# A change to a kernel

A Trainium2 kernel in raw Bass. Each change is traced through the code before it is run; then its result is given, and at the end why.

## The inputs

From the reference program:

~~~python
D_MODEL = 1024
BATCH = 1
SEQ = 256
DEPTH = 1
N_META = 16
EPS = 1e-6
BLOCK = 128
D_RNN = D_MODEL
RG_BLOCKS = 8
RG_BS = D_RNN // RG_BLOCKS
CONV_W = 4
RG_C = 8.0
MLA_HEADS = 16
Q_LORA = 384
KV_LORA = 256
QK_NOPE = 64
QK_ROPE = 32
V_DIM = 64
ROPE_BASE = 10000.0
PEER_HEADS = 8
PEER_NKEYS = 128
PEER_EXPERTS = PEER_NKEYS * PEER_NKEYS
PEER_QDIM = 256
PEER_TOPK = 16
IN_SIZES = (D_RNN, D_RNN, Q_LORA, KV_LORA, QK_ROPE, D_MODEL, D_MODEL)
IN_SPLITS = tuple(int(s) for s in np.cumsum(IN_SIZES)[:-1])
D_IN = int(sum(IN_SIZES))
DEPTH_2 = 2
N_A_LAYERS = DEPTH_2 // 2
N_B_LAYERS = DEPTH_2 - N_A_LAYERS
D_FF = ((8 * D_MODEL // 3) + 127) // 128 * 128
CONV_WIDTH = 31
HEAD_DIM = 128
N_HEADS = D_MODEL // HEAD_DIM
MOBA_BLOCK = 256
MOBA_TOPK = 3
Q_CHUNK = 32
RMS_EPS = 1e-6
LN_EPS = 1e-5
MACARON_WEIGHT = 0.5
NEG_INF = -1e30
_drawn_inputs = setup_inputs
def setup_inputs(seed=0):
    out = dict(first_inputs(seed))
    for name, value in second_inputs(seed + 1).items():
        if name != "x":
            out[name + "_2"] = value
    return out
def setup_inputs(seed=0):
    import zlib
    import numpy as np
    out = dict(_drawn_inputs(seed))
    spreads = {}
    factors = {'norm1_g': 3.36,
     'rg_ba': 8.0,
     'rg_bx': 6.246,
     'q_norm_g': 6.457,
     'kv_norm_g': 6.664,
     'final_g': 4.05,
     'ffn_norm_post_2': 3.606,
     'mix_norm_pre_2': 3.025,
     'mix_norm_post_2': 2.845,
     'conv_ln_b_2': 2.671,
     'kv_norm_2': 4.657,
     'norm2_g': 5.156,
     'conv_b_in_2': 4.89,
     'conv_b_dw_2': 3.556}
    for name, (base, spread) in spreads.items():
        noise = np.random.default_rng([zlib.crc32(name.encode()), seed]).standard_normal(out[name].shape)
        drawn = base * np.exp(spread * noise) if base else spread * noise
        out[name] = __import__('jax').numpy.asarray(drawn.astype(out[name].dtype))
    for name, factor in factors.items():
        out[name] = (out[name] * factor).astype(out[name].dtype)
    return out
~~~

## The kernel

This version passes the check below. Parts that the changes do not touch are left out, as marked.

~~~python
from contextlib import ExitStack
import numpy as np
import concourse.bass as bass
from concourse import mybir
ACT = mybir.ActivationFunctionType
ALU = mybir.AluOpType
AX = mybir.AxisListType
BF16 = mybir.dt.bfloat16
F32 = mybir.dt.float32
F32R = mybir.dt.float32r
I32 = mybir.dt.int32
U32 = mybir.dt.uint32
D = 1024
NC = D // 128
NMETA = 16
NX = 256
T = NMETA + NX
NFF = 22
HEADS1 = 16
NOPE, ROPE, VD = 64, 32, 64
HEADS2 = 8
PH, PK, NKEY = 8, 16, 128
CW, DWW = 4, 31
SLAB = 8
NRAW, NSPLIT = 3, 4
NPE = 3
LAG = 1
BIG = 1e30
PARAMS = (
# ... lines 30 to 35 left out
PCOL = {}
# ... lines 37 to 40 left out
NPAR = _n
def n_tiles():
    block1 = 8 * (2 + 1 + 3 + 8 + 8 + 8 + 8) + 16 + 3 * 16 + 2 * 8 + 2 * 8 + 3 * 64
    peer = 8 * 16 + 2 * 128 * 8
    block2 = 4 * (8 * 44 + 22 * 8) + 8 * 16 + 64 + 8 * 16 + 64 + 64
    return block1 + peer + block2
NSLAB = -(-n_tiles() // SLAB)
class Queue:
    def __init__(self, engine, sem):
        self.e, self.sem, self.n, self.seen = engine, sem, 0, {}
    def __call__(self, ins):
        ins.then_inc(self.sem, 1)
        self.n += 1
        return (self.sem, self.n)
    def last(self):
        return (self.sem, self.n)
    def wait(self, *tokens):
        for sem, value in tokens:
            if value > self.seen.get(id(sem), 0):
                self.seen[id(sem)] = value
                self.e.wait_ge(sem, value)
class Program:
    def __init__(self, nc, stream):
        self.nc, self.stream = nc, stream
        self.ctx = ExitStack()
        sem = lambda name: self.ctx.enter_context(nc.semaphore(name))
        self.sem = sem
        self.V = Queue(nc.vector, sem("s_dve"))
        self.A = Queue(nc.scalar, sem("s_act"))
        self.P = Queue(nc.tensor, sem("s_pe"))
        self.G = Queue(nc.gpsimd, sem("s_pool"))
        self.S = Queue(nc.sync, sem("s_sp"))
        self.order = []
        self.PS = self.ctx.enter_context(nc.psum_tensor("PS", [128, 8, 512], F32))
        self.free = [[] for _ in range(8)]
        self.cnt = 0
    def sb(self, name, shape, dt=F32, ctx=None, side="left"):
        return (ctx or self.ctx).enter_context(self.nc.sbuf_tensor(name, shape, dt, side=side))
    def load(self, dst, src, queue=None):
        sem = self.sem(f"s_ld{self.cnt}")
        self.cnt += 1
        (queue or self.S).e.dma_start(dst, src).then_inc(sem, 16)
        return (sem, 16)
    def fence(self):
        ends = [q.last() for q in (self.V, self.A, self.P, self.G)]
        for q in (self.V, self.A, self.G):
            q.wait(*ends)
    def bank(self, b):
        self.P.wait(*self.free[b])
        self.free[b] = []
        return self.PS[:, b, :]
    def ring_init(self):
        nc = self.nc
        self.raw = [self.sb(f"raw{i}", [128, SLAB * 128]) for i in range(NRAW)]
        self.whi = [self.sb(f"whi{i}", [128, SLAB * 128], F32R) for i in range(NSPLIT)]
        self.wlo = [self.sb(f"wlo{i}", [128, SLAB * 128], F32R) for i in range(NSPLIT)]
        self.s_raw = [self.sem(f"s_raw{i}") for i in range(NRAW)]
        self.hi_tok, self.lo_tok, self.used = {}, {}, {}
        self.pos, self.ready, self.lo_next = 0, 0, 0
    def fetch(self, s):
        if s >= NSLAB:
            return
        if s >= NRAW:
            self.S.wait(self.lo_tok[s - NRAW])
        self.S.e.dma_start(self.raw[s % NRAW][:, :], self.stream[s]).then_inc(self.s_raw[s % NRAW], 16)
    def landed(self, s):
        return (self.s_raw[s % NRAW], 16 * (s // NRAW + 1))
    def split_hi(self, s):
        self.A.wait(self.landed(s), *([self.used[s - NSPLIT]] if s >= NSPLIT else []))
        self.hi_tok[s] = self.A(self.nc.scalar.activation(self.whi[s % NSPLIT][:, :], self.raw[s % NRAW][:, :], ACT.Copy))
    def split_lo(self, s):
        hi, lo = self.whi[s % NSPLIT], self.wlo[s % NSPLIT]
        self.V.wait(self.landed(s), self.hi_tok[s], *([self.used[s - NSPLIT]] if s >= NSPLIT else []))
        self.lo_tok[s] = self.V(self.nc.vector.tensor_tensor(lo[:, :], self.raw[s % NRAW][:, :], hi[:, :].bitcast(F32),
                                                             ALU.subtract))
        self.fetch(s + NRAW)
# ... lines 117 to 130 left out
    def tile(self, name, k, c, n=1):
        self.refill()
        s, j = divmod(self.pos, SLAB)
        assert j + n <= SLAB
        for i in range(n):
            self.order.append((name, k, c + i))
        self.P.wait(self.lo_tok[s])
        self.pos += n
        cols = slice(j * 128, (j + n) * 128)
        return self.whi[s % NSPLIT][:, cols], self.wlo[s % NSPLIT][:, cols]
    def tile_end(self, ins):
        if self.pos % SLAB == 0:
            t = self.P(ins)
            self.used[self.pos // SLAB - 1] = t
            return t
        return None
    def mm(self, out, l, r, start, stop):
        return self.nc.tensor.matmul(out, l, r, start=start, stop=stop, skip_group_check=True)
    def mm3(self, out, l, r, start=True, stop=True):
        self.mm(out, l[0], r[0], start, False)
        self.mm(out, l[0], r[1], False, False)
        return self.mm(out, l[1], r[0], False, stop)
    def wmm(self, out, name, k, c, x, start, stop, want=False):
        w = self.tile(name, k, c)
        ins = self.mm3(out, w, x, start, stop)
        t = self.tile_end(ins)
        if want and t is None:
            t = self.P(ins)
        return t
    def act(self, out, in_, func, after=(), **kw):
        self.A.wait(*after)
        return self.A(self.nc.scalar.activation(out, in_, func, **kw))
    def tt(self, out, a, b, op, after=()):
        self.V.wait(*after)
        return self.V(self.nc.vector.tensor_tensor(out, a, b, op))
    def ts(self, out, a, s1, s2, op0, op1=None, after=()):
        self.V.wait(*after)
        if op1 is None:
            return self.V(self.nc.vector.tensor_scalar(out, a, s1, s2, op0))
        return self.V(self.nc.vector.tensor_scalar(out, a, s1, s2, op0, op1))
    def stt(self, out, a, s, b, op0, op1, after=()):
        self.V.wait(*after)
        return self.V(self.nc.vector.scalar_tensor_tensor(out, a, s, b, op0, op1))
    def lo(self, lo, src, hi, after=()):
        return self.tt(lo, src, hi.bitcast(F32), ALU.subtract, after)
    def colsum(self, b, blocks, n):
        return ColSum(self, b, blocks, n)
    def spread(self, b, col, blocks, after):
        t = None
        for i, (c0, n) in enumerate(blocks):
            t = self.ts(self.diag[i][0:n, 0:n], self.ident[0:n, 0:n], col[0:n, i:i + 1], None, ALU.mult,
                        after=after)
        ps = self.bank(b)
        self.P.wait(t)
        for i, (c0, n) in enumerate(blocks):
            ins = self.mm(ps[:, c0:c0 + n], self.ones[0:n, :], self.diag[i][0:n, 0:n], i == 0, True)
        return self.P(ins)
    def rstd(self, cs, dim, eps, b):
        self.rstd_col(cs, dim, eps)
        return self.spread(b, self.rcol, cs.blocks, [self.rcol_tok])
    def rstd_col(self, cs, dim, eps):
        t = cs.done()
        for c, n, i0 in cs.spans():
            ta = self.act(self.std[0:n, i0:i0 + c], cs.ps[0:n, i0:i0 + c], ACT.Sqrt, after=[t], scale=1.0 / dim,
                          bias=eps[0:n, :])
        self.free[cs.b] = [ta]
        for c, n, i0 in cs.spans():
            self.V.wait(ta)
            self.rcol_tok = self.V(self.nc.vector.reciprocal(self.rcol[0:n, i0:i0 + c], self.std[0:n, i0:i0 + c]))
    def scale_split(self, xs, gs, rb, tmps, his, los, after=()):
        toks, late = [], None
        for x, g, tmp, hi, lo in zip(xs, gs, tmps, his, los):
            t = self.stt(tmp, x, g, rb, ALU.mult, ALU.mult, after=after)
            th = self.act(hi, tmp, ACT.Copy, after=[t, *after])
            if late:
                toks.append(self.lo(*late))
            late = (lo, tmp, hi, [th])
        toks.append(self.lo(*late))
        return toks
class ColSum:
    def __init__(self, pr, b, blocks, n):
        self.pr, self.b, self.blocks, self.n, self.i = pr, b, blocks, n, 0
        self.ps = pr.bank(b)
    def add(self, x, after):
        pr = self.pr
        pr.P.wait(*after)
        for j, (c0, n) in enumerate(self.blocks):
            self.ins = pr.mm(self.ps[0:n, j:j + 1], x[:, c0:c0 + n], pr.ones[:, 0:1],
                             self.i == 0 and j == 0, self.i == self.n - 1)
        self.i += 1
    def done(self):
        assert self.i == self.n
        return self.pr.P(self.ins)
    def spans(self):
        out = []
        for j, (c0, n) in enumerate(self.blocks):
            if out and out[-1][1] == n:
                out[-1] = (out[-1][0] + 1, n, out[-1][2])
            else:
                out.append((1, n, j))
        return out
XB = [(0, 128), (128, 128)]
TB = [(0, 128), (128, 128), (256, 16)]
def build(nc, stream, params, consts, xt, mt, keys, out, stop=None):
    pr = Program(nc, stream)
    V, A, P, G, S = pr.V, pr.A, pr.P, pr.G, pr.S
    sb, act, tt, ts, stt, lo = pr.sb, pr.act, pr.tt, pr.ts, pr.stt, pr.lo
    vec = nc.vector
    H = sb("H", [128, NC, T])
# ... lines 240 to 242 left out
    pr.ones, pr.ident = ones[:, :], con[:, :]
    pr.diag = [sb(f"diag{i}", [128, 128])[:, :] for i in range(3)]
    pr.std = sb("std", [128, 4])[:, :]
    pr.rcol = sb("rcol", [128, 4])[:, :]
    eps6 = sb("eps6", [128, 1])[:, :]
    eps5 = sb("eps5", [128, 1])[:, :]
    half = sb("half", [128, 4 * NC])
    pr.ring_init()
    X = [H[:, c, NMETA:T] for c in range(NC)]
# ... lines 252 to 263 left out
    def finish():
        V.wait(*[q.last() for q in (V, A, P, G)])
        t = V(vec.memset(pr.std[:, 0:1], 0.0))
        S.wait(t)
        t = pr.load(out, H[:, :, NMETA:T])
        S.wait(t)
        return pr.order
# ... lines 271 to 279 left out
def block1(pr, env):
    nc, V, A, P, G, S = pr.nc, pr.V, pr.A, pr.P, pr.G, pr.S
    act, tt, ts, stt, lo = pr.act, pr.tt, pr.ts, pr.stt, pr.lo
    H, X, col, consts, eps6 = env["H"], env["X"], env["col"], env["consts"], env["eps6"]
    vec = nc.vector
    ctx = ExitStack()
    sb = lambda name, shape, dt=F32: pr.sb(name, shape, dt, ctx)
    nh, nl = sb("nh", [128, NC, T], F32R), sb("nl", [128, NC, T], F32R)
    R = sb("R", [128, NC, T])
    XR = sb("XR", [128, NC, CW - 1 + T])
    XC = sb("XC", [128, NC, T])
# ... lines 291 to 299 left out
    oh, ol = sb("oh", [128, NC, NX], F32R), sb("ol", [128, NC, NX], F32R)
# ... lines 301 to 330 left out
    pr.free[7] = [ntok[-1]]
# ... lines 332 to 361 left out
        t1 = act(ckv[:, m, :], banks[m][:, 0:T], ACT.Copy, after=[done[m]])
        t2 = act(R[:, m, :], banks[m][:, 0:T], ACT.Square, after=[done[m], ntok[-1]])
        pr.free[m] = [t2]
# ... lines 365 to 368 left out
    pr.free[2] = [t]
# ... lines 370 to 381 left out
    pr.free[7] = [kvtok[-1]]
    qsum = pr.colsum(6, XB, 3)
    for m in range(3):
        t1 = act(cq[:, m, :], banks[3 + m][:, 0:NX], ACT.Copy, after=[done[3 + m]])
        t2 = act(R[:, 2 + m, 0:NX], banks[3 + m][:, 0:NX], ACT.Square, after=[done[3 + m]])
# ... lines 387 to 392 left out
    pr.free[7] = [qtok[-1]]
# ... lines 394 to 402 left out
        ps = pr.bank(br)[:, 0:T]
        tr = pr.wmm(ps, "rg_wa", m, 0, xc, True, True, want=True)
        t = act(R[:, m, :], ps, ACT.Sigmoid, after=[tr, qtok[-1], kvtok[-1]], bias=col("ba", m))
        pr.free[br] = [t]
        gtok["r", m] = t
        ps = pr.bank(bi)[:, 0:T]
        ti = pr.wmm(ps, "rg_wx", m, 0, xc, True, True, want=True)
        gtok["pe", m] = ti
        wait = [ti] + ([gtok["ix", m - 2]] if m >= 2 else [])
        ti = act(isig[:, m % 2, :], ps, ACT.Sigmoid, after=wait, bias=col("bx", m))
        pr.free[bi] = [ti]
        gtok["ix", m] = tt(XC[:, m, :], XC[:, m, :], isig[:, m % 2, :], ALU.mult, after=[ti])
        gtok["t", m] = act(XR[:, m, 0:T], R[:, m, :], ACT.Tanh, after=[t, gtok["c", m]], scale=ls[:, 9, m:m + 1])
    for m in range(NC):
        ps = pr.bank(m % 2)[:, 0:T]
# ... lines 418 to 424 left out
        gtok["c", m] = t
        wait = [t] + ([gtok["pe", m - 2]] if m >= 2 else [])
        th = act(xch[:, m % 2, :], XC[:, m, :], ACT.Copy, after=wait)
        gtok["x", m] = lo(xcl[:, m % 2, :], XC[:, m, :], xch[:, m % 2, :], [th, *wait])
# ... lines 429 to 433 left out
    ps = {ig: pr.bank(n) for n, ig in enumerate(vb)}
    for k in range(2):
        for g in range(2):
            w = pr.tile("ukv_v", k, 4 * g, 4)
# ... lines 438 to 445 left out
        pr.free[b] = [t_v]
# ... lines 447 to 449 left out
        for _ in range(n):
# ... lines 451 to 463 left out
    def project_k(h):
        ps = pr.bank(3)[:, 0:T]
        for k in range(2):
            t = pr.wmm(ps, "ukv_k", k, h // 2, kvn[k], k == 0, k == 1, want=k == 1)
        for j in range(2):
            s = (h + j) % 4
            wait = [t, t_kr] + ([s_done[h + j - 4]] if h + j >= 4 else [])
            th = act(Kh[0:64, s, :], ps[64 * j:64 * j + 64, :], ACT.Copy, after=wait)
            ktok[h + j] = lo(Kl[0:64, s, :], ps[64 * j:64 * j + 64, :], Kh[0:64, s, :], [th, *wait])
        pr.free[3] = [ktok[h + 1]]
    def project_q(h):
        ps = pr.bank(2)[:, 0:NX]
        for k in range(3):
            if h == 0:
                P.wait(qtok[k])
            t = pr.wmm(ps, "uq", k, h, qn[k], k == 0, k == 2, want=k == 2)
        wait = [s_done[h - 2]] if h >= 2 else []
        t = tt(qs[:, h % 2, :], ps, qtab[:, :], ALU.mult, after=[t, t_qt, *([qtk[h - 2]] if h >= 2 else [])])
        pr.free[2] = [t]
        th = act(qh[:, h % 2, :], qs[:, h % 2, :], ACT.Copy, after=[t, *wait])
        qtk[h] = lo(ql[:, h % 2, :], qs[:, h % 2, :], qh[:, h % 2, :], [th, *wait])
    seg = [NX, T]
    ptok = {"PT": [], "o": None}
    def scores(h):
        P.wait(qtk[h], ktok[h])
        for i in range(2):
            n = seg[i]
            ps = pr.bank(4 + i)[:, 0:n]
            c = slice(128 * i, 128 * i + 128)
            ins = pr.mm3(ps, (qh[:, h % 2, c], ql[:, h % 2, c]), (Kh[:, h % 4, 0:n], Kl[:, h % 4, 0:n]))
            s_done[h, i] = P(ins)
        s_done[h] = s_done[h, 1]
# ... lines 496 to 520 left out
        wait = [t] + ([ptok["O", h - 1]] if h else [])
# ... lines 522 to 524 left out
        pr.free[6] = [c]
        d = lo(PTl[0:16, 512:640], b7[0:16, 256:384], PTh[0:16, 512:640], [b])
        ptok["PT", h] = d
        pr.free[7] = [d]
    def outputs(h):
        ps = pr.bank(7)
# ... lines 531 to 535 left out
        ins = pr.mm3(ps[:, 128:256], (Vh[0:16, 2, c], Vl[0:16, 2, c]), (PTh[0:16, 512:640], PTl[0:16, 512:640]),
                     False, True)
# ... lines 538 to 542 left out
        pr.free[7] = [ptok["o"]]
    def rnn(h):
        if h < NC:
            m = h
            ta = act(R[:, m, :], R[:, m, :], ACT.Exp, after=[gtok["t", m]], scale=ls[:, 8, m:m + 1])
            t = tt(isig[:, m % 2, :], R[:, m, :], R[:, m, :], ALU.mult, after=[ta, gtok["ix", NC - 1]])
            gtok["s"] = stt(XR[:, m, 0:T], isig[:, m % 2, :], 1.0, XR[:, m, 0:T], ALU.add, ALU.mult, after=[t])
        if h == NC - 1:
# ... lines 551 to 558 left out
    for h in range(HEADS1):
# ... lines 560 to 569 left out
        outputs(h)
    ends = [fill["tok"]]
    t_ga = act(gate[2][:, :, :], gate[2][:, :, :], ACT.Sigmoid, after=ends)
    t_gr = act(gate[1][:, :, :], gate[1][:, :, :], ACT.Sigmoid, after=ends)
    t_ge = act(gate[0][:, :, :], gate[0][:, :, :], ACT.Gelu_apprx_tanh, after=ends)
    last_n1 = P.last()
    P.wait(ptok["o"])
    for m in range(NC):
        b = m % 6
        ps = pr.bank(b)[:, 0:NX]
        for k in range(NC):
            t = pr.wmm(ps, "w_attn_out", k, m, (oh[:, k, :], ol[:, k, :]), k == 0, k == NC - 1, want=k == NC - 1)
        t = tt(gate[2][:, m, :], ps, gate[2][:, m, :], ALU.mult, after=[t, t_ga])
        pr.free[b] = [t]
        t = tt(gate[0][:, m, :], gate[0][:, m, :], XR[:, m, NMETA:T], ALU.mult, after=[t_ge, gtok["h"]])
        th = act(nh[:, m, 0:NX], gate[0][:, m, :], ACT.Copy, after=[t, last_n1])
        t_hr = lo(nl[:, m, 0:NX], gate[0][:, m, :], nh[:, m, 0:NX], [th])
    att_read = P.last()
    P.wait(t_hr)
    mtok = []
    for m in range(NC):
        b = (m + 2) % 6
        ps = pr.bank(b)[:, 0:NX]
        for k in range(NC):
            t = pr.wmm(ps, "w_rnn_out", k, m, (nh[:, k, 0:NX], nl[:, k, 0:NX]), k == 0, k == NC - 1, want=k == NC - 1)
        t = tt(gate[1][:, m, :], ps, gate[1][:, m, :], ALU.mult, after=[t, t_gr])
        pr.free[b] = [t]
        t = tt(gate[1][:, m, :], gate[1][:, m, :], gate[2][:, m, :], ALU.add, after=[t])
        th = act(oh[:, m, :], gate[1][:, m, :], ACT.Copy, after=[t, att_read])
        mtok.append(lo(ol[:, m, :], gate[1][:, m, :], oh[:, m, :], [th]))
    xt = []
    for m in range(NC):
        b = (m + 4) % 6
        ps = pr.bank(b)[:, 0:NX]
        for k in range(NC):
            P.wait(mtok[k])
            t = pr.wmm(ps, "w_out", k, m, (oh[:, k, :], ol[:, k, :]), k == 0, k == NC - 1, want=k == NC - 1)
        xt.append(tt(X[m], X[m], ps, ALU.add, after=[t]))
        pr.free[b] = [xt[-1]]
    pr.xtok = xt
    ctx.close()
    pr.fence()
def norm_x(pr, X, xtok, sq, gs, eps, dst, b_sum=6, b_r=7, after=()):
    cs = pr.colsum(b_sum, XB, NC)
    for c in range(NC):
        t = pr.act(sq[:, c, :], X[c], ACT.Square, after=[xtok[c], *after])
        cs.add(sq[:, c, :], [t])
    rt = pr.rstd(cs, D, eps, b_r)
    rb = pr.PS[:, b_r, 0:NX]
    out = []
    for g, (h, l, tmp) in zip(gs, dst):
        out.append(pr.scale_split(X, g, rb, [tmp[:, c, :] for c in range(NC)], [h[:, c, :] for c in range(NC)],
                                  [l[:, c, :] for c in range(NC)], after=[rt, *after]))
    pr.free[b_r] = [out[-1][-1]]
    return out
def peer(pr, env):
    nc, V, A, P, G, S = pr.nc, pr.V, pr.A, pr.P, pr.G, pr.S
    act, tt, ts, stt, lo = pr.act, pr.tt, pr.ts, pr.stt, pr.lo
    X, col, consts, eps6, keys = env["X"], env["col"], env["consts"], env["eps6"], env["keys"]
    vec = nc.vector
    NU = 2 * PH
    right = ExitStack()
    left = ExitStack()
    cact = pr.sb("act", [128, NKEY * NX], F32, right, side="right")
    n2ctx = ExitStack()
    nh = pr.sb("n2h", [128, NC, NX], F32R, n2ctx, side="right")
    nl = pr.sb("n2l", [128, NC, NX], F32R, n2ctx, side="right")
    SCR = 80
    at = [SCR * NX]
    def scr(n, dt=F32):
        a = cact[:, at[0]:at[0] + n]
        at[0] += n
        return a.bitcast(dt) if dt is not F32 else a
    sc = scr(2 * NU * NKEY).rearrange("p (a u n) -> p a u n", a=2, u=NU)
    t12 = scr(2 * NU * PK).rearrange("p (a u n) -> p a u n", a=2, u=NU)
    i12 = scr(2 * NU * PK, U32).rearrange("p (a u n) -> p a u n", a=2, u=NU)
    f12 = scr(2 * NU * PK).rearrange("p (a u n) -> p a u n", a=2, u=NU)
    cand = [scr(256) for _ in range(2)]
    cand2 = [scr(256) for _ in range(2)]
    rep = [scr(128) for _ in range(2)]
    top = scr(NU * PK).rearrange("p (u n) -> p u n", u=NU)
    sel = scr(NU * PK, U32).rearrange("p (u n) -> p u n", u=NU)
    sab = [scr(NU * PK, U32).rearrange("p (u n) -> p u n", u=NU) for _ in range(2)]
    fab = [scr(NU * PK).rearrange("p (u n) -> p u n", u=NU) for _ in range(2)]
    hot = scr(4 * PK * PK).rearrange("p (u j a) -> p u j a", u=4, j=PK)
    iab = [scr(NU * PK).rearrange("p (u n) -> p u n", u=NU) for _ in range(2)]
    gs = scr(NU * PK).rearrange("p (u n) -> p u n", u=NU)
    gsum = scr(NU)
    io128 = scr(NKEY)
    io16 = io128[:, 0:PK]
    kraw = scr(2 * NKEY).rearrange("p (a n) -> p a n", a=2)
    sqs = cact[:, 0:NC * NX].rearrange("p (c t) -> p c t", c=NC)
    assert at[0] <= NKEY * NX
    n2tok = norm_x(pr, X, pr.xtok, sqs, [[col("g2", c) for c in range(NC)]], eps6, [(nh, nl, sqs)])[0]
    n2 = [(nh[:, c, :], nl[:, c, :]) for c in range(NC)]
    wq = ExitStack()
    kh = pr.sb("kh", [128, 2, NKEY], F32R, wq)
    kl = pr.sb("kl", [128, 2, NKEY], F32R, wq)
    q2h = pr.sb("q2h", [128, 2, NX], F32R, wq)
    q2l = pr.sb("q2l", [128, 2, NX], F32R, wq)
# ... lines 670 to 672 left out
    t_key = lo(kl[:, :, :], kraw, kh[:, :, :], [t])
    io = pr.load(io128, consts["iota"], A)
    tok = {}
    jobs = []
    def stage1(a, m):
        us = [m, PH + m]
        t = {}
        for u in us:
            V.wait(tok["sc", a, m])
            t[u] = V(vec.max(t12[:, a, u, 0:8], sc[:, a, u, :]))
        for u in us:
            V.wait(t[u])
            V(vec.max_index(i12[:, a, u, 0:8], t12[:, a, u, 0:8], sc[:, a, u, :]))
        yield
        for j, u in enumerate(us):
            V.wait(tok.get(("rep", j), t[u]))
            t[u] = V(vec.match_replace(rep[j], t12[:, a, u, 0:8], sc[:, a, u, :], -3.0e38))
        for j, u in enumerate(us):
            V.wait(t[u])
            t[u] = V(vec.max(t12[:, a, u, 8:16], rep[j]))
        for j, u in enumerate(us):
            V.wait(t[u])
            tok["rep", j] = V(vec.max_index(i12[:, a, u, 8:16], t12[:, a, u, 8:16], rep[j]))
        yield
    def stage2():
        t_f = V(vec.tensor_copy(f12[:, :, :, :], i12[:, :, :, :]))
        yield
        for u0 in range(0, NU, 2):
            us = [u0, u0 + 1]
            t = {}
            for j, u in enumerate(us):
                c4 = cand[j].rearrange("p (a b) -> p a b", a=PK)
                t[j] = tt(c4, t12[:, 0, u, :].unsqueeze(2).broadcast_to([128, PK, PK]),
                          t12[:, 1, u, :].unsqueeze(1).broadcast_to([128, PK, PK]), ALU.add, after=[V.last()])
            for j, u in enumerate(us):
                V.wait(t[j])
                t[j] = V(vec.max(top[:, u, 0:8], cand[j]))
            yield
            for j, u in enumerate(us):
                V.wait(t[j])
                V(vec.max_index(sel[:, u, 0:8], top[:, u, 0:8], cand[j]))
            for j, u in enumerate(us):
                t[j] = V(vec.match_replace(cand2[j], top[:, u, 0:8], cand[j], -3.0e38))
            yield
            for j, u in enumerate(us):
                V.wait(t[j])
                t[j] = V(vec.max(top[:, u, 8:16], cand2[j]))
            for j, u in enumerate(us):
                V.wait(t[j])
                V(vec.max_index(sel[:, u, 8:16], top[:, u, 8:16], cand2[j]))
            yield
        t = tt(gs[:, :, :], top[:, :, :], top[:, :, 0:1].broadcast_to([128, NU, PK]), ALU.subtract, after=[V.last()])
        ta = act(gs[:, :, :], gs[:, :, :], ACT.Exp, after=[t])
        t1 = ts(sab[0][:, :, :], sel[:, :, :], 4, None, ALU.logical_shift_right)
        t2 = ts(sab[1][:, :, :], sel[:, :, :], 15, None, ALU.bitwise_and)
        V.wait(t2)
        for a in range(2):
            t = V(vec.tensor_copy(fab[a][:, :, :], sab[a][:, :, :]))
        yield
        V.wait(ta)
        t1 = V(vec.tensor_reduce(gsum, gs[:, :, :], AX.X, ALU.add))
        V.wait(t1)
        t1 = V(vec.reciprocal(gsum, gsum))
        tok["gs"] = tt(gs[:, :, :], gs[:, :, :], gsum.unsqueeze(2).broadcast_to([128, NU, PK]), ALU.mult, after=[t1])
        yield
        V.wait(t, t_f, io)
        sh = [128, 4, PK, PK]
        for a in range(2):
            for u in range(0, NU, 4):
                t = tt(hot[:, :, :, :], fab[a][:, u:u + 4, :].unsqueeze(3).broadcast_to(sh),
                       io16.unsqueeze(1).unsqueeze(1).broadcast_to(sh), ALU.is_equal, after=[V.last()])
                yield
                t = tt(hot[:, :, :, :], hot[:, :, :, :], f12[:, a, u:u + 4, :].unsqueeze(2).broadcast_to(sh), ALU.mult,
                       after=[t])
                yield
                V.wait(t)
                tok["i"] = V(vec.tensor_reduce(iab[a][:, u:u + 4, :], hot[:, :, :, :], AX.X, ALU.add))
                yield
    def background():
        for a, m in order_a:
            yield from stage1(a, m)
        V.wait(V.last())
        yield from stage2()
    order_a = [(a, m) for m in range(PH) for a in range(2)]
    bg = background()
    qt = {}
    P.wait(t_key)
    groups = [order_a[0:5]] + [[x] for x in order_a[5:]]
    def key_scores(i, a, m, bank):
        ps = pr.bank(bank)[:, 0:256]
        P.wait(qt[i])
        for blk in range(2):
            c = slice(128 * blk, 128 * blk + 128)
            ins = pr.mm3(ps[:, c], (q2h[:, i % 2, c], q2l[:, i % 2, c]), (kh[:, a, :], kl[:, a, :]))
        t = P(ins)
        qt["s", i] = t
        t = act(sc[:, a, m:NU:PH, :], ps.rearrange("p (b n) -> p b n", b=2), ACT.Copy, after=[t])
        pr.free[bank] = [t]
        tok["sc", a, m] = t
    i = 0
    for gi, grp in enumerate(groups):
        bs = [(i + j) % 5 for j in range(len(grp))]
        pss = [pr.bank(b)[:, 0:NX] for b in bs]
        done = []
        for k in range(NC):
            P.wait(n2tok[k])
            for (a, m), ps in zip(grp, pss):
                t = pr.wmm(ps, "wq", k, 2 * m + a, n2[k], k == 0, k == NC - 1, want=k == NC - 1)
                if k == NC - 1:
                    done.append(t)
        for (a, m), ps, t, b in zip(grp, pss, done, bs):
            wait = [t] + ([qt["s", i - 2]] if i >= 2 else [])
            th = act(q2h[:, i % 2, :], ps, ACT.Copy, after=wait)
            qt[i] = lo(q2l[:, i % 2, :], ps, q2h[:, i % 2, :], [th, *wait])
            pr.free[b] = [qt[i]]
            if i:
                key_scores(i - 1, *order_a[i - 1], 5 + (i - 1) % 3)
            i += 1
        if i > 6:
            next(bg)
            next(bg)
    key_scores(i - 1, *order_a[i - 1], 5 + (i - 1) % 3)
    wq_end = [q.last() for q in (V, A, P)]
    wq.close()
    iT = [pr.sb(f"iT{a}", [128, NX], BF16, left) for a in range(2)]
    gp = [pr.sb(f"gp{a}", [128, NX], BF16, left) for a in range(3)]
    iorep = pr.sb("iorep", [128, NKEY * 8], BF16, left)
    A.wait(*wq_end)
    V.wait(*wq_end)
    def gather_routes():
        V(vec.tensor_copy(iorep[:, :].rearrange("p (i t) -> p i t", t=8), io128.unsqueeze(2).broadcast_to([128, NKEY, 8])))
        P.wait(tok["i"], tok["gs"])
        for a, src in enumerate((iab[0], iab[1], gs)):
            ps = pr.bank(4 + a)
            for blk in range(2):
                t = P(nc.tensor.transpose(ps[:, 128 * blk:128 * blk + 128],
                                          src[:, PH * blk:PH * blk + PH, :].rearrange("p u n -> p (u n)"), pr.ident))
            if a < 2:
                t = act(iT[a][:, :], ps[:, 0:NX], ACT.Copy, after=[t])
            else:
                r = hot.rearrange("p u j a -> p (u j a)")
                V.wait(t, tok["i"])
                t = V(vec.tensor_copy(gp[0][:, :], ps[:, 0:NX]))
                t = tt(r[:, 0:NX], ps[:, 0:NX], gp[0][:, :], ALU.subtract, after=[t])
                pr.free[6] = [t]
                V.wait(t)
                t2 = V(vec.tensor_copy(gp[1][:, :], r[:, 0:NX]))
                t = tt(r[:, NX:2 * NX], r[:, 0:NX], gp[1][:, :], ALU.subtract, after=[t2])
                V.wait(t)
                t = V(vec.tensor_copy(gp[2][:, :], r[:, NX:2 * NX]))
            if a < 2:
                pr.free[4 + a] = [t]
            tok["T", a] = t
    state = {"bg": True}
    chunk = lambda e: cact[:, e * NX:(e + 1) * NX]
    for e in range(NKEY):
        if e == SCR:
            for _ in bg:
                pass
            gather_routes()
            A.wait(tok["T", 0], tok["T", 1], tok["T", 2])
        b = e % 4
        ps = pr.bank(b)[:, 0:NX]
        for k in range(NC):
            t = pr.wmm(ps, "uT", k, e, n2[k], k == 0, k == NC - 1, want=k == NC - 1)
        t = act(chunk(e), ps, ACT.Gelu_apprx_tanh, after=[t, *n2tok[-1:]])
        pr.free[b] = [t]
        tok["act"] = t
        if e < SCR:
            next(bg, None)
    u_end = P.last()
    n2ctx.close()
    cctx = ExitStack()
    TG = 8
    ohA = [pr.sb(f"ohA{i}", [128, NKEY, TG], BF16, cctx, side="right") for i in range(2)]
    ohB = [[pr.sb(f"ohB{i}{p}", [128, NKEY, TG], BF16, cctx, side="right") for p in range(3)] for i in range(1)] * 2
    oh1 = pr.sb("oh1", [128, NKEY, TG], BF16, cctx, side="right")
    V.wait(u_end, tok["act"])
    V.wait(tok["T", 0], tok["T", 1], tok["T", 2])
    io3 = iorep[:, :].rearrange("p (i t) -> p i t", t=TG)
    cview = cact[:, :].rearrange("p (i t) -> p t i", t=NX)
    used = {}
    shp = [128, NKEY, TG]
    for g in range(NX // TG):
        s = g % 2
        cols = slice(TG * g, TG * g + TG)
        bc = lambda x: x[:, cols].unsqueeze(1).broadcast_to(shp)
        if g >= 2:
            V.wait(used[g - 2])
        ta = tt(ohA[s][:, :, :], bc(iT[1]), io3, ALU.is_equal)
        t1 = tt(oh1[:, :, :], bc(iT[0]), io3, ALU.is_equal, after=[V.last()])
        V.wait(t1)
        if g >= 1:
            V.wait(used[g - 1])
        for p in range(3):
            t1 = tt(ohB[s][p][:, :, :], oh1[:, :, :], bc(gp[p]), ALU.mult)
        P.wait(ta, t1)
        for q in range(TG // 4):
            bk = 4 + (2 * g + q) % 4
            ps = pr.bank(bk)
            for j in range(4):
                x = 4 * q + j
                for p in range(3):
                    ins = pr.mm(ps[:, 128 * j:128 * j + 128], ohA[s][:, :, x], ohB[s][p][:, :, x], p == 0 and j == 0,
                                p == 2)
            t = P(ins)
            t0 = TG * g + 4 * q
            v = cview[:, t0:t0 + 4, :]
            t_c = tt(v, ps.rearrange("p (t i) -> p t i", t=4), v, ALU.mult, after=[t])
            pr.free[bk] = [t_c]
        used[g] = t
    c_end = [t_c, P.last()]
    cctx.close()
    left.close()
    vctx = ExitStack()
    NCF = 3
    ch = pr.sb("ch", [128, NCF, NX], F32R, vctx, side="right")
    cl = pr.sb("cl", [128, NCF, NX], F32R, vctx, side="right")
    A.wait(*c_end)
    V.wait(*c_end)
    pss = [pr.bank(b)[:, 0:NX] for b in range(NC)]
    vt, ct = {}, {}
    def split_coef(e):
        if e >= NKEY:
            return
        wait = [vt[e - NCF]] if e >= NCF else []
        th = act(ch[:, e % NCF, :], chunk(e), ACT.Copy, after=wait)
        ct[e] = lo(cl[:, e % NCF, :], chunk(e), ch[:, e % NCF, :], [th, *wait])
    for e in range(NCF):
        split_coef(e)
    for e in range(NKEY):
        P.wait(ct[e])
        for m in range(NC):
            t = pr.wmm(pss[m], "v", e, m, (ch[:, e % NCF, :], cl[:, e % NCF, :]), e == 0, e == NKEY - 1,
                       want=m == NC - 1 or e == NKEY - 1)
            if e == NKEY - 1:
                vt["out", m] = t
        vt[e] = t
        split_coef(e + NCF)
    pr.xtok = []
    for m in range(NC):
        t = tt(X[m], X[m], pss[m], ALU.add, after=[vt["out", m]])
        pr.free[m] = [t]
        pr.xtok.append(t)
    vctx.close()
    right.close()
    pr.fence()
class PreNorm:
    def __init__(self, pr, X, sq, sets, eps):
        self.pr, self.X, self.sq, self.sets, self.eps = pr, X, sq, sets, eps
        self.toks = [[] for _ in sets]
        self.sqt = []
    def chunk(self, c, xt):
        pr, X = self.pr, self.X
        for i, (g, hi, lo) in enumerate(self.sets[:1]):
            self.split(i, c, xt)
        self.sqt.append(pr.act(self.sq[:, c, :], X[c], ACT.Square, after=[xt]))
    def split(self, i, c, xt):
        pr, X = self.pr, self.X
        g, hi, lo = self.sets[i]
        th = pr.act(hi[:, c, :], X[c], ACT.Copy, after=[xt], scale=g[c])
        self.toks[i].append(pr.stt(lo[:, c, :], X[c], g[c], hi[:, c, :].bitcast(F32), ALU.mult, ALU.subtract, after=[th]))
    def sums(self):
        cs = self.pr.colsum(6, XB, NC)
        for c in range(NC):
            cs.add(self.sq[:, c, :], [self.sqt[c]])
        self.cs = cs
        self.pr.rstd_col(cs, D, self.eps)
    def spread(self, rbs):
        pr = self.pr
        t = pr.spread(7, pr.rcol, XB, [pr.rcol_tok])
        t = pr.act(rbs, pr.PS[:, 7, 0:NX], ACT.Copy, after=[t])
        pr.free[7] = [t]
        return t
def block2(pr, env, stop):
    nc, V, A, P, G, S = pr.nc, pr.V, pr.A, pr.P, pr.G, pr.S
    act, tt, ts, stt, lo = pr.act, pr.tt, pr.ts, pr.stt, pr.lo
    X, col, consts, eps6, eps5, half = env["X"], env["col"], env["consts"], env["eps6"], env["eps5"], env["half"]
    vec = nc.vector
    ctx = ExitStack()
    nh = pr.sb("bnh", [128, NC, NX], F32R, ctx)
    nl = pr.sb("bnl", [128, NC, NX], F32R, ctx)
    F = pr.sb("F", [128, NC, NX], F32, ctx)
    sq = pr.sb("bsq", [128, NC, NX], F32, ctx)
    rbs = pr.sb("rbs", [128, NX], F32, ctx)[:, :]
    n = [(nh[:, c, :], nl[:, c, :]) for c in range(NC)]
    gains = lambda name: [col(name, c) for c in range(NC)]
    halves = lambda i: [half[:, i * NC + c:i * NC + c + 1] for c in range(NC)]
    pre = lambda name: PreNorm(pr, X, sq, [(gains(name), nh, nl)], eps6)
    def groups(p, name, ms, x, bank0, nb, on_done, first=4):
        ms = list(ms)
        bank = lambda i: bank0 + i % nb
        pss = [pr.bank(bank(i))[:, 0:NX] for i in range(first)]
        toks = [None] * first
        for k in range(NC):
            P.wait(p.toks[0][k])
            for i in range(first):
                toks[i] = pr.wmm(pss[i], name, k, ms[i], x[k], k == 0, k == NC - 1, want=k == NC - 1)
        p.sums()
        todo = [(ms[i], pss[i], bank(i), toks[i]) for i in range(first)]
        for i in range(first, len(ms)):
            ps = pr.bank(bank(i))[:, 0:NX]
            for k in range(NC):
                t = pr.wmm(ps, name, k, ms[i], x[k], k == 0, k == NC - 1, want=k == NC - 1)
            if i == first:
                rt = p.spread(rbs)
# ... lines 979 to 982 left out
    def post_norm(gain, x, xtok, weights, kx, follow, bias=None):
        late, cs = None, None
        before = [P.last(), V.last()]
        for m in range(NC):
            b = m % 6
            ps = pr.bank(b)[:, 0:NX]
            for k in range(kx):
                if m == 0:
                    P.wait(xtok[k])
                t = pr.wmm(ps, weights, k, m, x[k], k == 0, k == kx - 1, want=k == kx - 1)
            if late:
                cs = cs or pr.colsum(6, XB, NC)
                cs.add(*late)
            if m == 0:
                act(pr.std[:, 2:3], pr.ones[:, 0:1], ACT.Sqrt, after=[A.last()])
            kw = {"bias": bias[m]} if bias else {}
            late = (sq[:, m, :], [act(sq[:, m, :], ps, ACT.Square, after=[t, *before], **kw)])
# ... lines 1000 to 1002 left out
        rt = pr.rstd(cs, D, eps6, 7)
        rb = pr.PS[:, 7, 0:NX]
        pr.xtok = []
        for c in range(NC):
            u = stt(F[:, c, :], F[:, c, :], gain[c], rb, ALU.mult, ALU.mult, after=[rt, t])
            pr.xtok.append(tt(X[c], X[c], F[:, c, :], ALU.add, after=[u]))
            if follow and c:
                follow.chunk(c - 1, pr.xtok[c - 1])
        pr.free[7] = [pr.xtok[-1]]
        if follow:
            follow.chunk(NC - 1, pr.xtok[-1])
    def final(follow):
        cs = pr.colsum(6, XB, NC)
        for c in range(NC):
            cs.add(sq[:, c, :], [act(sq[:, c, :], X[c], ACT.Square, after=[pr.xtok[c]])])
        rt = pr.rstd(cs, D, eps6, 7)
        for c in range(NC):
            pr.xtok[c] = stt(X[c], X[c], col("gf", c), pr.PS[:, 7, 0:NX], ALU.mult, ALU.mult, after=[rt])
            follow.chunk(c, pr.xtok[c])
        pr.free[7] = [pr.xtok[-1]]
# ... lines 1023 to 1049 left out
        def finish_lo():
            j = st["late"]
            htok[j] = lo(hl[:, j, :], hf[:, j % 3, :], hh[:, j, :], [ended["hi", j]])
# ... lines 1053 to 1057 left out
    def conv(p, follow):
# ... lines 1059 to 1065 left out
        NDG = 2 * DWW
# ... lines 1067 to 1078 left out
        def diagonals(i):
            if i >= NPE * DWW:
                return
            c, k = NC - NPE + i // DWW, i % DWW
            s = i % NDG
            j = k * NC + c
            wait = [dgused[i // DWW - 2]] if i >= NDG else []
            th = act(dgh[:, s, :], pr.ident, ACT.Copy, after=wait, scale=whf[:, j:j + 1])
            G.wait(*wait)
            dg[i] = [th, G(nc.gpsimd.tensor_scalar(dgl[:, s, :], pr.ident, wl[:, j:j + 1], None, ALU.mult))]
        def taps(c):
            t = ts(w[:, c, :], u[:, c, 0:NX], col("wdw", c), col("bdw", c), ALU.mult, ALU.add, after=[st["u", c], t_pad])
            yield
            for k in range(1, DWW):
                t = stt(w[:, c, :], u[:, c, k:k + NX], col("wdw", k * NC + c), w[:, c, :], ALU.mult, ALU.add, after=[t])
                if k == DWW - 1:
                    wt[c] = t
                yield
        running = []
        def run(n):
            for _ in range(n):
                if not running:
                    return
                g = running.pop(0)
                try:
                    next(g)
                    running.insert(1, g)
                except StopIteration:
                    pass
# ... lines 1108 to 1158 left out
        pr.free[6] = [t]
# ... lines 1160 to 1165 left out
        pr.free[7] = [t]
# ... lines 1167 to 1176 left out
        pr.free[7] = [t]
# ... lines 1178 to 1183 left out
    def attention(p, follow):
# ... lines 1185 to 1204 left out
        def k_done(m, ps, b, t, rt):
            wait = [ktok[m - 2]] if m >= 2 else []
            t = tt(ks[:, m % 2, :], ps, rbs, ALU.mult, after=[t, rt, *wait])
            pr.free[b] = [t]
            th = act(Kh[:, m, :], ks[:, m % 2, :], ACT.Copy, after=[t])
            ktok[m] = lo(Kl[:, m, :], ks[:, m % 2, :], Kh[:, m, :], [th])
            p.split(1, m, pr.xtok[m])
# ... lines 1212 to 1216 left out
        ps = {ig: pr.bank(2 + j) for j, ig in enumerate(vb)}
        for k in range(NC):
            for g in range(2):
                w = pr.tile("wv", k, 4 * g, 4)
# ... lines 1221 to 1230 left out
        oh, ol = kvh, kvl
        kv_read = t
        def project_q(h):
            ps = pr.bank(h % 2)[:, 0:NX]
            for k in range(NC):
                P.wait(p.toks[1][k])
                t = pr.wmm(ps, "wq2", k, h, n[k], k == 0, k == NC - 1, want=k == NC - 1)
            old = [qt[h - 2]] if h >= 2 else []
            t = stt(qs[:, h % 2, :], ps, -(128.0 ** -0.5), rbs, ALU.mult, ALU.mult, after=[t, *old])
            pr.free[h % 2] = [t]
            wait = [s_done[h - 2]] if h >= 2 else []
            th = act(qh[:, h % 2, :], qs[:, h % 2, :], ACT.Copy, after=[t, *wait])
            qt[h] = lo(ql[:, h % 2, :], qs[:, h % 2, :], qh[:, h % 2, :], [th, *wait])
        seg = [(0, 128), (128, 256)]
        def scores(h):
            P.wait(qt[h], ktok[h])
            for i, (c0, nn) in enumerate(seg):
                c = slice(128 * i, 128 * i + 128)
                ins = pr.mm3(pr.bank(2 + i)[:, 0:nn], (qh[:, h % 2, c], ql[:, h % 2, c]),
                             (Kh[:, h, 0:nn], Kl[:, h, 0:nn]))
                s_done[h, i] = P(ins)
            s_done[h] = s_done[h, 1]
# ... lines 1253 to 1268 left out
        def transposes(h):
            P.wait(*tk["p", h, 0], *tk["p", h, 1])
            ps = pr.bank(4)
            for j in range(3):
                c = slice(128 * j, 128 * j + 128)
                ins = nc.tensor.transpose(ps[:, c], Pt[:, c], pr.ident)
            t = P(ins)
            tk["T", h] = t
            wait = [t] + ([tk["O", h - 1]] if h else [])
            th = act(PTh[:, :], ps[:, 0:384], ACT.Copy, after=wait)
            tk["PT", h] = lo(PTl[:, :], ps[:, 0:384], PTh[:, :], [th, *wait])
            pr.free[4] = [tk["PT", h]]
        def outputs(h):
            ps = pr.bank(5)
            P.wait(tk["PT", h], t_v)
            c = slice(128 * h, 128 * h + 128)
            pr.mm3(ps[:, 0:256], (Vh[:, 0, c], Vl[:, 0, c]), (PTh[:, 0:256], PTl[:, 0:256]), True, False)
            t = P(pr.mm3(ps[:, 128:256], (Vh[:, 1, c], Vl[:, 1, c]), (PTh[:, 256:384], PTl[:, 256:384]), False, True))
            tk["O", h] = t
            th = act(oh[:, h, :], ps[:, 0:256], ACT.Copy, after=[t, kv_read])
            tk["o", h] = lo(ol[:, h, :], ps[:, 0:256], oh[:, h, :], [th, kv_read])
            pr.free[5] = [tk["o", h]]
# ... lines 1291 to 1350 left out
def lay_stream(order, a):
    m = matrices(a)
    out = np.zeros((NSLAB, 128, SLAB, 128), np.float32)
    for i, (name, k, c) in enumerate(order):
        out[i // SLAB, :, i % SLAB, :] = m[name][128 * k:128 * k + 128, 128 * c:128 * c + 128]
    return out.reshape(NSLAB, 128, SLAB * 128)
# ... lines 1357 to 1373 left out
def constants():
# ... lines 1375 to 1387 left out
    return {
        "ident": np.eye(128, dtype=f), "qtab": qtab.astype(f), "ktab": np.concatenate([cos, sin]).astype(f),
        "mask1": mask1, "alibi": alibi.astype(f), "iota": np.tile(np.arange(NKEY, dtype=f), (128, 1)),
    }
def kernel(**inputs):
# ... lines 1393 to 1397 left out
    def dram(name, shape, dt=F32):
        return nc.dram_tensor(name, shape, dt, kind="ExternalInput").ap()
    def given(name, value):
        arrays[name] = np.ascontiguousarray(value)
        return dram(name, arrays[name].shape, mybir.dt.from_np(arrays[name].dtype))
# ... lines 1403 to 1408 left out
    out = nc.dram_tensor("out", (128, NC, NX), F32, kind="ExternalOutput").ap()
# ... lines 1410 to 1415 left out
~~~

## The check

Each version is built for the chip and then run in the instruction-level simulator with its race detector on. The run must end, and the outputs must be finite and agree with the reference within bounds. A version can fail by a data race, a semaphore race, a deadlock, NaN or inf, wrong values, a read of memory that it has not written, or a refusal by the build. The simulator fills memory that was never written with NaN and refuses most reads of bytes that still belong to an earlier tile. The race detector takes semaphore waits and drains, with what follows from them, as order. Queue order serves between TensorE's matmuls and transposes, except in the row-tile case below; on another engine it does not order a compute instruction's write after an earlier compute instruction's read, whatever the distance. It also counts as data races, when nothing orders them, two engines on one PSUM bank and 32-partition quadrant, reads included; two matmuls from different row tiles of one tiling mode into one bank and quadrant; and two Pool instructions in which different Q7 cores both read or both write the same 16 partitions, the cores being counted from each operand's start partition. A wait on an engine's compute instruction covers its earlier compute instructions. Most reads of SBUF or PSUM bytes last written under another tensor's name are refused, padding included.

## Change 1, to the kernel above

~~~diff
--- before.py
+++ after.py
@@ -634,7 +634,7 @@
     n2ctx = ExitStack()
     nh = pr.sb("n2h", [128, NC, NX], F32R, n2ctx, side="right")
     nl = pr.sb("n2l", [128, NC, NX], F32R, n2ctx, side="right")
-    SCR = 80
+    SCR = NKEY // 2
     at = [SCR * NX]
     def scr(n, dt=F32):
         a = cact[:, at[0]:at[0] + n]
@@ -794,13 +794,17 @@
     key_scores(i - 1, *order_a[i - 1], 5 + (i - 1) % 3)
     wq_end = [q.last() for q in (V, A, P)]
     wq.close()
+    HK = NKEY // 2
+    TG = 8
     iT = [pr.sb(f"iT{a}", [128, NX], BF16, left) for a in range(2)]
     gp = [pr.sb(f"gp{a}", [128, NX], BF16, left) for a in range(3)]
-    iorep = pr.sb("iorep", [128, NKEY * 8], BF16, left)
+    iorep = pr.sb("iorep", [128, NKEY * TG], BF16, left)
+    oh1 = pr.sb("oh1", [128, HK, TG], BF16, left)[:, :, :]
+    io3 = iorep[:, :].rearrange("p (i t) -> p i t", t=TG)
     A.wait(*wq_end)
     V.wait(*wq_end)
     def gather_routes():
-        V(vec.tensor_copy(iorep[:, :].rearrange("p (i t) -> p i t", t=8), io128.unsqueeze(2).broadcast_to([128, NKEY, 8])))
+        t = V(vec.tensor_copy(io3, io128.unsqueeze(2).broadcast_to([128, NKEY, TG])))
         P.wait(tok["i"], tok["gs"])
         for a, src in enumerate((iab[0], iab[1], gs)):
             ps = pr.bank(4 + a)
@@ -809,6 +813,7 @@
                                           src[:, PH * blk:PH * blk + PH, :].rearrange("p u n -> p (u n)"), pr.ident))
             if a < 2:
                 t = act(iT[a][:, :], ps[:, 0:NX], ACT.Copy, after=[t])
+                pr.free[4 + a] = [t]
             else:
                 r = hot.rearrange("p u j a -> p (u j a)")
                 V.wait(t, tok["i"])
@@ -816,21 +821,70 @@
                 t = tt(r[:, 0:NX], ps[:, 0:NX], gp[0][:, :], ALU.subtract, after=[t])
                 pr.free[6] = [t]
                 V.wait(t)
-                t2 = V(vec.tensor_copy(gp[1][:, :], r[:, 0:NX]))
-                t = tt(r[:, NX:2 * NX], r[:, 0:NX], gp[1][:, :], ALU.subtract, after=[t2])
+                t = V(vec.tensor_copy(gp[1][:, :], r[:, 0:NX]))
+                t = tt(r[:, NX:2 * NX], r[:, 0:NX], gp[1][:, :], ALU.subtract, after=[t])
                 V.wait(t)
                 t = V(vec.tensor_copy(gp[2][:, :], r[:, NX:2 * NX]))
-            if a < 2:
-                pr.free[4 + a] = [t]
             tok["T", a] = t
-    state = {"bg": True}
     chunk = lambda e: cact[:, e * NX:(e + 1) * NX]
+    cview = cact[:, :].rearrange("p (i t) -> p t i", t=NX)
+    NG = NX // TG
+    def coefs(half, ohA, ohB):
+        i0 = half * HK
+        ctk = {}
+        def onehots(g):
+            if g >= NG:
+                return
+            s = g % 2
+            bc = lambda x, n: x[:, TG * g:TG * g + TG].unsqueeze(1).broadcast_to([128, n, TG])
+            if g >= 2:
+                V.wait(ctk["pe", g - 2])
+            tt(ohA[s], bc(iT[1], NKEY), io3, ALU.is_equal)
+            t = tt(oh1, bc(iT[0], HK), io3[:, i0:i0 + HK, :], ALU.is_equal, after=[V.last()])
+            V.wait(t)
+            for p in range(3):
+                t = tt(ohB[s][p], oh1, bc(gp[p], HK), ALU.mult)
+            ctk["oh", g] = t
+        def multiply(g):
+            v = cview[:, TG * g:TG * g + TG, i0:i0 + HK]
+            ps = pr.PS[:, 4 + g % 4, :].rearrange("p (t i) -> p t i", t=TG)
+            tok["coef"] = tt(v, ps, v, ALU.mult, after=[ctk["pe", g], tok["act"]])
+            pr.free[4 + g % 4] = [tok["coef"]]
+        onehots(0)
+        for g in range(NG):
+            if g:
+                multiply(g - 1)
+            onehots(g + 1)
+            s = g % 2
+            ps = pr.bank(4 + g % 4)
+            P.wait(ctk["oh", g])
+            for x in range(TG):
+                for p in range(3):
+                    ins = pr.mm(ps[:, HK * x:HK * x + HK], ohA[s][:, :, x], ohB[s][p][:, :, x], p == 0 and x == 0, p == 2)
+            ctk["pe", g] = P(ins)
+            tok["C"] = ctk["pe", g]
+            yield
+        multiply(NG - 1)
+        yield
+    TAIL = NKEY - 16
+    assert at[0] <= TAIL * NX
+    bf = cact[:, TAIL * NX:].bitcast(BF16)
+    part = lambda o, n: bf[:, o * TG:(o + n) * TG].rearrange("p (i t) -> p i t", t=TG)
+    cgen = None
     for e in range(NKEY):
-        if e == SCR:
+        if e == HK:
             for _ in bg:
                 pass
             gather_routes()
             A.wait(tok["T", 0], tok["T", 1], tok["T", 2])
+            V.wait(tok["T", 0], tok["T", 1], tok["T", 2])
+            cgen = coefs(0, [part(s * NKEY, NKEY) for s in range(2)],
+                         [[part(2 * NKEY + (3 * s + p) * HK, HK) for p in range(3)] for s in range(2)])
+        if e == TAIL:
+            for _ in cgen:
+                pass
+            cgen = None
+            A.wait(tok["C"], tok["coef"])
         b = e % 4
         ps = pr.bank(b)[:, 0:NX]
         for k in range(NC):
@@ -838,59 +892,21 @@
         t = act(chunk(e), ps, ACT.Gelu_apprx_tanh, after=[t, *n2tok[-1:]])
         pr.free[b] = [t]
         tok["act"] = t
-        if e < SCR:
+        if e < HK:
             next(bg, None)
+        elif cgen and (e - HK) * 2 % 3 < 2:
+            next(cgen, None)
     u_end = P.last()
     n2ctx.close()
-    cctx = ExitStack()
-    TG = 8
-    ohA = [pr.sb(f"ohA{i}", [128, NKEY, TG], BF16, cctx, side="right") for i in range(2)]
-    ohB = [[pr.sb(f"ohB{i}{p}", [128, NKEY, TG], BF16, cctx, side="right") for p in range(3)] for i in range(1)] * 2
-    oh1 = pr.sb("oh1", [128, NKEY, TG], BF16, cctx, side="right")
-    V.wait(u_end, tok["act"])
-    V.wait(tok["T", 0], tok["T", 1], tok["T", 2])
-    io3 = iorep[:, :].rearrange("p (i t) -> p i t", t=TG)
-    cview = cact[:, :].rearrange("p (i t) -> p t i", t=NX)
-    used = {}
-    shp = [128, NKEY, TG]
-    for g in range(NX // TG):
-        s = g % 2
-        cols = slice(TG * g, TG * g + TG)
-        bc = lambda x: x[:, cols].unsqueeze(1).broadcast_to(shp)
-        if g >= 2:
-            V.wait(used[g - 2])
-        ta = tt(ohA[s][:, :, :], bc(iT[1]), io3, ALU.is_equal)
-        t1 = tt(oh1[:, :, :], bc(iT[0]), io3, ALU.is_equal, after=[V.last()])
-        V.wait(t1)
-        if g >= 1:
-            V.wait(used[g - 1])
-        for p in range(3):
-            t1 = tt(ohB[s][p][:, :, :], oh1[:, :, :], bc(gp[p]), ALU.mult)
-        P.wait(ta, t1)
-        for q in range(TG // 4):
-            bk = 4 + (2 * g + q) % 4
-            ps = pr.bank(bk)
-            for j in range(4):
-                x = 4 * q + j
-                for p in range(3):
-                    ins = pr.mm(ps[:, 128 * j:128 * j + 128], ohA[s][:, :, x], ohB[s][p][:, :, x], p == 0 and j == 0,
-                                p == 2)
-            t = P(ins)
-            t0 = TG * g + 4 * q
-            v = cview[:, t0:t0 + 4, :]
-            t_c = tt(v, ps.rearrange("p (t i) -> p t i", t=4), v, ALU.mult, after=[t])
-            pr.free[bk] = [t_c]
-        used[g] = t
-    c_end = [t_c, P.last()]
-    cctx.close()
-    left.close()
     vctx = ExitStack()
     NCF = 3
+    ohA = [pr.sb(f"ohA{i}", [128, NKEY, TG], BF16, vctx, side="right")[:, :, :] for i in range(2)]
+    ohB = [[pr.sb(f"ohB{i}{p}", [128, HK, TG], BF16, vctx, side="right")[:, :, :] for p in range(3)] for i in range(2)]
     ch = pr.sb("ch", [128, NCF, NX], F32R, vctx, side="right")
     cl = pr.sb("cl", [128, NCF, NX], F32R, vctx, side="right")
-    A.wait(*c_end)
-    V.wait(*c_end)
-    pss = [pr.bank(b)[:, 0:NX] for b in range(NC)]
+    A.wait(u_end, tok["coef"])
+    V.wait(u_end, tok["act"])
+    pss = [pr.bank(m // 2)[:, NX * (m % 2):NX * (m % 2) + NX] for m in range(NC)]
     vt, ct = {}, {}
     def split_coef(e):
         if e >= NKEY:
@@ -900,22 +916,31 @@
         ct[e] = lo(cl[:, e % NCF, :], chunk(e), ch[:, e % NCF, :], [th, *wait])
     for e in range(NCF):
         split_coef(e)
+    cgen = coefs(1, ohA, ohB)
     for e in range(NKEY):
+        if e == HK - NCF:
+            for _ in cgen:
+                pass
+            A.wait(tok["coef"])
+            V.wait(tok["coef"])
         P.wait(ct[e])
         for m in range(NC):
-            t = pr.wmm(pss[m], "v", e, m, (ch[:, e % NCF, :], cl[:, e % NCF, :]), e == 0, e == NKEY - 1,
+            t = pr.wmm(pss[m], "v", e, m, (ch[:, e % NCF, :], cl[:, e % NCF, :]), e == 0 and m % 2 == 0, e == NKEY - 1,
                        want=m == NC - 1 or e == NKEY - 1)
             if e == NKEY - 1:
                 vt["out", m] = t
         vt[e] = t
         split_coef(e + NCF)
+        if e < HK - NCF and e % 2 == 0:
+            next(cgen, None)
     pr.xtok = []
     for m in range(NC):
         t = tt(X[m], X[m], pss[m], ALU.add, after=[vt["out", m]])
-        pr.free[m] = [t]
+        pr.free[m // 2] = [t]
         pr.xtok.append(t)
     vctx.close()
     right.close()
+    left.close()
     pr.fence()
 class PreNorm:
     def __init__(self, pr, X, sq, sets, eps):
~~~

### Trace

1. Hunks in order.
- `SCR` goes from 80 to 64: scratch inside `cact` starts at element 16384.
- `HK = 64`, `TG = 8`; new `oh1` `[128, 64, 8]` bf16 on the left; `io3` is named earlier.
- `gather_routes`: tokens renamed, `pr.free[4 + a]` moved up.
- New generator `coefs(half, ...)`: one-hots, matmuls into banks `4 + g % 4`, in-place multiply of `cview`. Half 0 runs inside the `uT` loop, with operands in `cact[:, TAIL * NX:]`, `TAIL = 112`.
- The old coefficient block and `c_end` go; `ohA`, `ohB` move into `vctx`; `pss[m]` becomes half of bank `m // 2`.
- Half 1 runs inside the `v` loop; start flag `e == 0 and m % 2 == 0`; `pr.free[m // 2]`; `left.close()` moves last.

2. Does the scratch reach the tail? Elements: `sc` 4096, `t12/i12/f12` 1536, `cand`, `cand2` 1024, `rep` 256, `top`, `sel` 512, `sab`, `fab` 1024, `hot` 1024, `iab` 512, `gs` 256, `gsum` 16, `io128` 128, `kraw` 256: 10640. 16384 + 10640 = 27024, below 112 × 256 = 28672, so the assert holds. `bf` has 8192 bf16 elements; the parts use (2 × 128 + 6 × 64) × 8 = 5120. In bounds.

3. Space, against the unchanged `wq` phase, whose peak is `nh`, `nl` 16384 B plus `kh`, `kl`, `q2h`, `q2l` 6144 B. The `uT` phase holds 16384 B plus `iT` 1024, `gp` 1536, `iorep` 2048, `oh1` 1024 = 5632 B. The `v` phase holds `ohA` 4096, `ohB` 6144, `ch`, `cl` 6144 = 16384 B plus 5632 B. Both lie 512 B under that peak.

4. Does `chunk(64)` overwrite live scratch? At `e == 64`, `bg` is drained and `A.wait(tok["T", 0], tok["T", 1], tok["T", 2])` follows. `tok["T", 2]` is the last Vector instruction, so it covers every Vector scratch read, the `io128` copy included. It follows `V.wait(t, tok["i"])` on the last transposes, which covers the TensorE reads of `iab` and `gs`. Closed.

5. First reads in `coefs(0)`. `V.wait(tok["T", 0], tok["T", 1], tok["T", 2])` orders `iT`, `gp` and `io3` before `onehots(0)`. `oh1` lies over `wq` bytes, released by `V.wait(*wq_end)`; it is written with `after=[V.last()]`, which covers the previous group's reads, and is read after `V.wait(t)`. The tail parts are written whole under the name `act` before `P.wait(ctk["oh", g])`, a wait on the last of the five writes. All operands are SBUF bf16 starting at partition 0.

6. Slots and banks in `coefs`. g = 0: `onehots(0)` fills slot 0, `onehots(1)` slot 1, matmuls go to bank 4 after `pr.free[4]` from the gather. g = 1: `multiply(0)`, then `onehots(2)` rewrites slot 0 after `V.wait(ctk["pe", 0])`; bank 5. g = 4: bank 4 waits on `pr.free[4]`, set by `multiply(0)`. g = 31: `onehots(32)` returns, bank 7, then `multiply(31)`. The `uT` matmuls stay in banks `e % 4`. Each bank is handed from TensorE to Vector and back by a wait.

7. Flags in `coefs`: eight column ranges of 64 fill 512 columns, with start only at `p == 0 and x == 0`. The Trainium skill, "PSUM — Partial Sum Buffer", states that the start flag clears the written-bits of the whole bank and a later matmul overwrites where the bit is clear. So x = 1..7 overwrite at p = 0 and add at p = 1, 2. Partition is the `iT[1]` key, column the `iT[0]` key minus `i0`, matching `cview[..., i0:i0 + HK]`.

8. Trips of half 0. For d = e − 64 = 0, 1, 2, `d * 2 % 3` is 0, 2, 1: two steps in three, 32 steps over e = 64..111, g = 0..31. The drain at e = 112 emits `multiply(31)`. `multiply` touches chunks 0..63 after `tok["act"]`, a later activation. `chunk(112)` overwrites the tail only after `A.wait(tok["C"], tok["coef"])`. Every wait names an instruction already emitted, so no cycle forms.

9. Waits removed with the old block. `ohA`, `ohB`, `ch`, `cl` take the bytes of `nh`, `nl`; `A.wait(u_end, tok["coef"])` and `V.wait(u_end, tok["act"])` replace the old guards. `split_coef(0..2)` reads chunks finished by half 0; its `lo` follows `th`. Half 1 steps at e = 0, 2, ..., 60, 31 steps; the drain at e = 61 emits g = 31 and `multiply(31)`. At e = 60 `split_coef(63)` needs only half 0; at e = 61 `split_coef(64)` follows `A.wait(tok["coef"])`. Sound.

10. Two accumulation groups per bank. At e = 0, m = 0 starts and clears bank 0, m = 1 finds its columns 256..511 clear and overwrites, later trips add. No other start lands in banks 0..3, since `coefs` keeps to 4..7. The sums are right.

11. Evacuation. At e = 127 TensorE emits m = 0 (bank 0, columns 0..255, token `vt["out", 0]`), then three matmuls for m = 1 (bank 0, columns 256..511). The reader is `tt(X[m], X[m], pss[m], ALU.add, after=[vt["out", m]])`. For m = 0 does Vector hold any wait at or past `vt["out", 1]`? `split_coef(e + NCF)` returns early from e = 125, so the last such wait is on `vt[124]`. `refill` is left out; the printed `split_lo` waits on `used[s - NSPLIT]`. Tile counts 592, 128 and 1024 are multiples of 8, so trip 127 is one slab, its `used` token exists only after m = 7, and no `tile` call lies between it and the adds. TensorE has no wait on the add either. The Vector read of bank 0 and the m = 1 writes into bank 0, all 128 partitions, are unordered. The same PSUM page warns that different columns of one bank and quadrant still collide, and the check counts that as a data race. It repeats for m = 2, 4, 6 in banks 1, 2, 3. Odd m waits on the bank's last write.

12. Weighing. Bounds, space, first reads, slot reuse, flags and waits of steps 2 to 10 close on printed lines. Step 11 stays open: the missing order is in the semaphore graph on every schedule, and nothing met earlier stops the build or the run. The forecast is a data race, a PSUM bank conflict between the add of `pss[0]` and the final matmuls into `pss[1]`.

Verdict before the run: it fails with a data race (chance of passing: 4 in 100).

### Result

The version failed with a data race.

~~~text
PsumBankConflict: PSUM bank conflict (core 0): DVE READ(PS) and the earlier PE WRITE(PS) both use PSUM bank 0, partitions 0-31, and nothing orders them: the earlier instruction is PE instruction #10294 and engine DVE is only synchronized with PE instructions through #10291.
Prior Instruction I-16916 :  PE Matmult out=[dt.float32@PS_set+256:[[4096, 128], [1, 256]]] in=[dt.float32r@ch_set+256:[[768, 128], [1, 256]], dt.float32r@wlo1_set+128:[[1024, 128], [1, 128]]] start_tensor_calc=False stop_tensor_calc=True tile_size=(128, 128) tile_position=(0, 0)  update:S[s_pe]++1
Current Instruction I-16936 : DVE TensorTensor wait:S[s_pe]>=564 out=[dt.float32@H_set+16:[[2176, 128], [1, 256]]] in=[dt.float32@H_set+16:[[2176, 128], [1, 256]], dt.float32@PS_set:[[4096, 128], [1, 256]]] op=AluOpType.add  update:S[s_dve]++1
~~~

## Trying a fix

Step 11 found it. PE instruction #10294 is the last `w[1]` x `ch` matmul of m = 1, writing bank 0 at `PS_set+256`; the DVE add of `pss[0]` waits only for `s_pe` >= 564, which reaches #10291, the end of m = 0. Each even m needs the token of m + 1.

~~~diff
--- before.py
+++ after.py
@@ -936,5 +936,5 @@
     pr.xtok = []
     for m in range(NC):
-        t = tt(X[m], X[m], pss[m], ALU.add, after=[vt["out", m]])
+        t = tt(X[m], X[m], pss[m], ALU.add, after=[vt["out", m | 1]])
         pr.free[m // 2] = [t]
         pr.xtok.append(t)
~~~

`m | 1` gives 1, 1, 3, 3, 5, 5, 7, 7, so each add waits until both halves of its bank are written; all eight tokens exist before the adds. `pr.free[m // 2]` ends on the odd add, which covers the even one. No space or count changes. What remains is a second fault, hidden behind this one, in block 2 or in an earlier value, since the first run stopped before any comparison. Chance of passing: 86 in 100.

The patched version passed the check.

The run confirms that `m | 1` closes the conflict, with the other lines unchanged; the patched version was not run on a chip. It cures the fault. It gives up only the overlap of an even add with the next m's matmuls in its bank, which was the hazard. The forecast's "What remains is a second fault" is not borne out: the run reported none.

## Why change 1 failed

Two engines must be ordered per PSUM bank and 32-partition quadrant, even on disjoint columns. The check states this, and so does the Trainium skill, "PSUM — Partial Sum Buffer". Before the change, `pss = [pr.bank(b)[:, 0:NX] for b in range(NC)]` gave each m its own bank.

A chip would be harmed whenever the two accesses overlap: that page reports a collision error and mostly wrong data for the reader.

The trace in hindsight. Step 11 decided it, and it holds: it named the pair that the message reports.

It rested partly on the left-out `refill` to exclude a later Vector wait on TensorE; the message settles that for the first add. The repeat for m = 2, 4, 6 is not reported, but follows from the same line, and `m | 1` covers it.

Step 3 compared against the `wq` phase, of which lines 670 to 672 are left out, and step 10 relied on the written-bits; the patched version builds and passes in the simulator, which agrees with both. The trace named no second fault, and the run showed none.

To carry over. When a change packs several matmul outputs into one PSUM bank, check that every Vector or Scalar access to that bank is ordered by waits, before or after, against each matmul into the same bank and 32-partition quadrant. A wait on the last matmul into its own columns does not order it against a later matmul into other columns.
